# A change to a kernel

A Trainium2 kernel in raw Bass. Each change is traced through the code before it is run; then its result is given, and at the end why.

## The inputs

From the reference program:

~~~python
D_MODEL = 1024
BATCH = 1
SEQ = 128
DEPTH = 1
DEC_BATCH = 1
DEC_SEQ = 2048
PAST_LEN = 128
GRID_W = 64
D_MIX = D_MODEL
D_ATT = D_MIX // 2
D_CONV = D_MIX - D_ATT
HEAD_DIM = 64
V_DIM = 2 * HEAD_DIM
N_ATT_HEADS = D_ATT // V_DIM
CONV_W = 3
ROPE_FREQS = HEAD_DIM // 4
ROPE_BASE = 10000.0
Q_BLOCK = 128
EPS = 1e-6
SPLITS = (D_ATT, D_ATT, D_ATT, D_ATT, D_CONV, D_CONV, D_CONV, D_CONV)
D_IN = sum(SPLITS)
kernel_name = "hymba_diffattn_shortconv_dit_step"
_drawn_inputs = setup_inputs
def setup_inputs(seed: int = 0) -> dict:
    key = jax.random.key(seed)
    ks = jax.random.split(key, 20)
    f = jnp.float32
    nrm = lambda k, s, sc: jax.random.normal(k, s, f) * sc
    return {
        "x_prompt": nrm(ks[0], (BATCH, SEQ, D_MODEL), 1.0),
        "x_sample": nrm(ks[1], (DEC_BATCH, DEC_SEQ, D_MODEL), 1.0),
        "cache_k": nrm(ks[2], (DEC_BATCH, DEPTH, PAST_LEN, N_ATT_HEADS, 2, HEAD_DIM), 1.0),
        "cache_v": nrm(ks[3], (DEC_BATCH, DEPTH, PAST_LEN, N_ATT_HEADS, V_DIM), 1.0),
        "c": nrm(ks[4], (DEC_BATCH, D_MODEL), 1.0),
        "c_ctx": nrm(ks[5], (D_MODEL,), 1.0),
        "norm_w": 1.0 + nrm(ks[6], (DEPTH, D_MODEL), 0.02),
        "w_ada": nrm(ks[7], (DEPTH, D_MODEL, 3 * D_MODEL), 0.5 * D_MODEL ** -0.5),
        "b_ada": nrm(ks[8], (DEPTH, 3 * D_MODEL), 0.02),
        "w_in": nrm(ks[9], (DEPTH, D_MODEL, D_IN), D_MODEL ** -0.5),
        "q_norm_w": 1.0 + nrm(ks[10], (DEPTH, HEAD_DIM), 0.02),
        "k_norm_w": 1.0 + nrm(ks[11], (DEPTH, HEAD_DIM), 0.02),
        "lambda_q1": nrm(ks[12], (DEPTH, HEAD_DIM), 0.1),
        "lambda_k1": nrm(ks[13], (DEPTH, HEAD_DIM), 0.1),
        "lambda_q2": nrm(ks[14], (DEPTH, HEAD_DIM), 0.1),
        "lambda_k2": nrm(ks[15], (DEPTH, HEAD_DIM), 0.1),
        "subln_w": 1.0 + nrm(ks[16], (DEPTH, V_DIM), 0.02),
        "conv_w": nrm(ks[17], (DEPTH, CONV_W, D_CONV), CONV_W ** -0.5),
        "conv_b": nrm(ks[18], (DEPTH, D_CONV), 0.02),
        "w_out": nrm(ks[19], (DEPTH, D_MIX, D_MODEL), D_MIX ** -0.5),
    }
def setup_inputs(seed=0):
    import zlib
    import numpy as np
    out = dict(_drawn_inputs(seed))
    spreads = {}
    factors = {'cache_k': 8.0,
     'cache_v': 8.0,
     'norm_w': 2.843,
     'q_norm_w': 8.0,
     'k_norm_w': 2.739,
     'lambda_q1': 8.0,
     'lambda_k1': 4.597,
     'lambda_q2': 64.0,
     'lambda_k2': 8.0,
     'subln_w': 64.0,
     'conv_b': 26.682}
    for name, (base, spread) in spreads.items():
        noise = np.random.default_rng([zlib.crc32(name.encode()), seed]).standard_normal(out[name].shape)
        drawn = base * np.exp(spread * noise) if base else spread * noise
        out[name] = __import__('jax').numpy.asarray(drawn.astype(out[name].dtype))
    for name, factor in factors.items():
        out[name] = (out[name] * factor).astype(out[name].dtype)
    return out
~~~

## The kernel

This version passes the check below. Parts that the changes do not touch are left out, as marked.

~~~python
import math
from contextlib import ExitStack
import numpy as np
import concourse.bass as bass
from concourse import mybir
F32 = mybir.dt.float32
F32R = mybir.dt.float32r
ALU = mybir.AluOpType
ACT = mybir.ActivationFunctionType
AX = mybir.AxisListType
P = 128
D = 1024
DJ = D // P
SAMPLE, PROMPT, CACHE = 2048, 128, 128
T = SAMPLE + PROMPT
KEYS = SAMPLE + CACHE
KCOLS = KEYS + PROMPT
H = 4
HD = 64
N = 512
NG = -(-T // N)
GW = -(-T // (NG * 64)) * 64
GROUPS = [(g * GW, min(GW, T - g * GW)) for g in range(NG)]
# ... lines 24 to 26 left out
XGROUPS = [(g * XG, XG) for g in range(SAMPLE // XG)] + [(SAMPLE, PROMPT)]
XN = len(XGROUPS)
KT = KEYS // P
TILES = T // P
# ... lines 31 to 34 left out
CV = 5
CV_UNITS = CV * NG
QT = SAMPLE // P
NORM_AT = {2: 0, 4: 1, 5: 2, 6: 3}
ITS = H * QT // 4
TGROUPS = [(0, 4), (4, 4), (8, 4), (12, 4), (16, 1)]
# ... lines 41 to 48 stand in the diff
    if isinstance(value, int) and value <= 0:
        return
    eng.wait_ge(sem, value)
def hymba_layer(nc, a):
    spill = {}
    for name, shape in (("k", [H, 2, P, KCOLS]), ("q", [H, 2, P, T]), ("v", [H, P, TILES, P]),
                        ("ga", [H, P, T]), ("cv", [H, 2, P, T]), ("att", [H, P, T])):
        spill[name] = nc.dram_tensor(f"spill_{name}", shape, F32, kind="Internal").ap()
    ctx = ExitStack()
    with ctx:
        def sb(name, shape, dt=F32, c=ctx):
            return c.enter_context(nc.sbuf_tensor(name, shape, dt))
        def sem(name):
            return ctx.enter_context(nc.semaphore(name))
        ps = ctx.enter_context(nc.psum_tensor("ps", [P, 8, N], F32))
        cst = sb("cst", [P, 3, P])
        ident, ones, blk = cst[:, 0], cst[:, 1], cst[:, 2]
        small = sb("small", [P, 67])
        norm_w, qk_w, subln = small[:, 0:8], small[:, 8:10], small[:, 10:11]
# ... lines 68 to 88 stand in the diff
                wad = sb("wad", [P, 4, 4, DJ, P], F32, mctx)
# ... lines 90 to 97 stand in the diff
                qx = sb("qx", [P, 8, N], F32, qctx)
            w = sb("w", [P, 5, 2, DJ, P], F32R, actx)
            raw = sb("raw", [P, 2, DJ, P], F32, actx)
            scr = sb("scr", [P, 8000], F32, actx)
        with ExitStack() as bctx:
# ... lines 103 to 106 left out
            with ExitStack() as kctx:
                sb("kpad", [P, P], F32, kctx)
                kp = sb("kp", [P, H, T], F32R, kctx)
# ... lines 110 to 158 left out
        gcb = scr[:, g0:g0 + T]
        def useq(tg):
            c0, n = GROUPS[tg]
            return [(ub, c0, slice(0, n))] if tg < TG else [(ub, c0, slice(0, SPLIT)), (up, 0, slice(SPLIT, n))]
        def behind(tg):
            return (GROUPS[tg][0] - 1 if tg else 0), (T if tg == TG else GROUPS[tg][0] + GROUPS[tg][1] - 1)
        def useq_behind(tg):
            c0, c1 = behind(tg)
            return [(ub, c0, slice(0, c1 - c0))] if tg < TG else \
                [(ub, c0, slice(0, SAMPLE - c0)), (up, 0, slice(SAMPLE - c0, c1 - c0))]
        s_const = sem("s_const")
        s_x = [sem(f"s_x{i}") for i in range(2)]
        s_wada = [sem(f"s_wada{i}") for i in range(4)]
# ... lines 172 to 180 stand in the diff
        mod_cp = sem("mod_cp")
        mod_tr = sem("mod_tr")
        s_raw2 = [sem(f"s_raw2{i}") for i in range(2)]
# ... lines 184 to 193 left out
        mod_ch = sem("mod_ch")
        sq_ready = sem("sq_ready")
        sum_mm = sem("sum_mm")
        std_ready = sem("std_ready")
        rstd_ready = sem("rstd_ready")
        xn_ready = sem("xn_ready")
        h32_ready = sem("h32_ready")
        hhi_ready = sem("hhi_ready")
        hlo_ready = sem("hlo_ready")
        w_hi = sem("w_hi")
        w_lo = sem("w_lo")
# ... lines 205 to 273 left out
        CHUNKS = 32
        QKC, CVC = 4, 12
# ... lines 276 to 281 left out
        def v_tiles(g):
            return range(max(0, 2 * g - 3), 2 * g - 1) if g < XN else range(2 * g - 3, TILES)
        def trbank(g):
            cnt = TGROUPS[g][1]
            return ps[:, 5 + g % 2, 0:cnt * P] if g < 4 else ps[:, 4, 2 * P:(2 + cnt) * P]
        @block.sync
        def _(sp):
            def load_w(c, buf):
                sp.dma_start(raw[:, buf], a["w_in"][c]).then_inc(s_raw[buf], 16)
            sp.dma_start(cst[:], a["cst"]).then_inc(s_const, 16)
            sp.dma_start(small[:], a["small"]).then_inc(s_const, 16)
            sp.dma_start(lamv[:], a["lam"]).then_inc(s_const, 16)
# ... lines 294 to 304 stand in the diff
            def load_xs(g):
                c0, n = XGROUPS[g]
                sp.dma_start(xbuf(g), a["xT"][:, :, c0:c0 + n]).then_inc(s_x[g % 2], 16)
# ... lines 308 to 313 left out
            load_w(0, 0)
            load_w(1, 1)
# ... lines 316 to 323 left out
            for hl, src in ((0, vhi), (1, vlo)):
                sp.dma_start(spill["k"][:, hl, :, T:KCOLS].rearrange("h p t -> p h t"),
                             src.rearrange("p (h t) -> p h t", h=H)).then_inc(stored, 16)
# ... lines 327 to 339 stand in the diff
                    load_xs(g + 1)
# ... lines 341 to 350 stand in the diff
                    sp.wait_ge(hlo_ready, XN)
                    sp.dma_start(scr[:, 0:2 * T], a["rope"]).then_inc(s_rope, 16)
                for t in v_tiles(g):
# ... lines 354 to 357 left out
            for h in range(H):
                for u in range(QK_UNITS):
                    c0, n = GROUPS[u % NG]
                    if u == 2:
                        sp.wait_ge(w_lo, 6 + 2 * h)
                        load_w(7 + 2 * h, 1)
                    if u == 7:
                        sp.wait_ge(w_lo, 7 + 2 * h)
                        load_w(8 + 2 * h, 0)
# ... lines 367 to 371 left out
                    for hl, src in ((0, qhi), (1, qlo)):
                        sp.dma_start(dst[h, hl, :, c0:c0 + n], src[u % 2][:, 0:n]).then_inc(q_stored[u % 2], 16)
# ... lines 374 to 391 left out
            def load_prompt():
                for head in range(H):
                    for hl in range(2):
                        for ver in range(2):
                            half = HD * (hl ^ ver)
                            sp.dma_start(f32(qp[half:half + HD, ver, 2 * head:2 * head + 2]),
                                         spill["q"][head, hl, :, SAMPLE:T].rearrange("(m d) t -> d m t", m=2))\
                                .then_inc(s_p, 16)
                        sp.dma_start(f32(kp[HD * hl:HD * hl + HD, head, 0:2 * P].rearrange("p (m t) -> p m t", m=2)),
                                     spill["k"][head, hl, :, SAMPLE:T].rearrange("(m d) t -> d m t", m=2))\
# ... lines 402 to 407 stand in the diff
                for hl, src in ((0, chi), (1, clo)):
                    sp.dma_start(spill["cv"][f, hl, :, c0:c1], src[:, 0:c1 - c0]).then_inc(stored, 16)
            def first_keys(k0, k1, c0, done):
                for hl in range(2):
                    sp.dma_start(f32(kb[HD * hl:HD * hl + HD, 0, :, k0:k1]),
                                 spill["k"][0, hl, :, c0:c0 + k1 - k0].rearrange("(m d) t -> d m t", m=2)).then_inc(done, 16)
            for f in range(H):
                c = CVC + CV * f
                for tg in range(NG):
                    c0, n = GROUPS[tg]
                    if tg == 0:
                        sp.wait_ge(w_lo, c + 2)
# ... lines 420 to 431 stand in the diff
                    if not (f == H - 1 and tg == TG):
                        store_conv(f, tg)
                    if f == H - 1 and tg < TG:
# ... lines 435 to 438 left out
                                sp.wait_ge(q_stored[i], 32 * H * QK_UNITS // 2)
                        sp.wait_ge(z_mm, CV0 + CV_UNITS * f + CV * (tg + 1))
# ... lines 441 to 448 stand in the diff
            first_keys(SAMPLE, KEYS, T, s_k)
            load_q(3, 0, 3 * P)
# ... lines 451 to 456 left out
            def load_wo(n):
                wait(sp, c_wlo, n - 1)
                sp.dma_start(worw[:, n % 2], a["w_out"][n]).then_inc(c_raw[n % 2], 16)
            def load_att(tg):
                c0, n = GROUPS[tg]
                wait(sp, c_lo, 4 * tg)
# ... lines 463 to 470 left out
            def load_mix(tg):
                c0, n = GROUPS[tg]
                par = tg % 2
                wait(sp, o_mm, DJ * (tg - 1))
# ... lines 475 to 477 left out
            def load_x(tg):
                c0, n = GROUPS[tg]
                par = tg % 2
                wait(sp, o_used, DJ * (tg - 1))
# ... lines 482 to 523 left out
        def _(pool):
            pool.memset(sc[:], 0.0).then_inc(sc_zero, 1)
# ... lines 526 to 528 left out
            def qk_unit(h, u, unit=True, lo=True):
                k = QK_UNITS * h + u
                b = u % 2
                if unit:
                    n = GROUPS[u % NG][1]
                    t1, t2 = qt1[b][:, 0:n], qt2[b][:, 0:n]
                    cols = slice(GROUPS[u % NG][0], GROUPS[u % NG][0] + n)
# ... lines 536 to 538 left out
                    wait(pool, q_hi, k - 1)
                    wait(pool, q_lo, k - 1)
                    pool.tensor_tensor(t1, qzn[b][:, 0:n], cosT[:, cols], ALU.mult).then_inc(p_t1, 1)
                    pool.wait_ge(sh_ready, k + 1)
                    pool.tensor_tensor(t2, t2, sinT[:, cols], ALU.mult).then_inc(p_t2, 1)
                    pool.wait_ge(p_t1, 1 + k + 1)
                    pool.wait_ge(p_t2, k + 1)
                    pool.tensor_tensor(t1, t1, t2, ALU.add).then_inc(zr_ready, 1)
# ... lines 547 to 563 left out
            def factors(n, t):
                b = t % 2
                pool.wait_ge(rden_done, n + 1)
                pool.tensor_tensor(stt[:, b, 6, 2:4], stt[:, b, 6, 0:2], lamc[:, :], ALU.mult).then_inc(rl_done, 1)
# ... lines 568 to 578 left out
                for i, (k0, k1) in enumerate(((1024, 1536), (1536, KEYS))):
                    pool.wait_ge(e1_done, 3 * n + 1 + 2 * i)
                    pool.wait_ge(e0_done, 3 * n + 1 + 2 * i)
                    add = pool.tensor_tensor(e0[:, t, k0:k1], e0[:, t, k0:k1], e1[:, b, k0:k1], ALU.add)
                add.then_inc(a1_ready, 1)
            for t in range(4):
                factors(t, t)
            with pool.Fori(1, ITS) as it:
                for t in range(4):
                    factors(4 * it + t, t)
        @block.tensor
        def _(pe):
            def spread(g):
                pe.wait_ge(dg_ready, g + 1)
                wait(pe, xn_ready, g - 1)
# ... lines 594 to 606 stand in the diff
                mm.then_inc(z_mm, 1)
            pe.wait_ge(s_const, 48)
            def mod_turn(hf):
                pe.wait_ge(mod_cp, hf + 1)
                for i in range(4 * hf, 4 * hf + 4):
                    mm = pe.matmul(ps[:, 7, 2 * i:2 * i + 2], modr[:, i * P:(i + 1) * P], sel[:], start=True, stop=True)
                mm.then_inc(mod_tr, 1)
            def columns(out, rhs_of):
                for j in range(DJ):
# ... lines 616 to 633 stand in the diff
                pe.wait_ge(s_wada[hf], 16)
                columns(ps[:, hf, :], lambda j: wad[:, hf, :, j, :]).then_inc(mod_mm, 1)
                if hf > 0:
                    mod_turn(hf - 1)
                if hf == 2:
                    spread(0)
            mod_turn(3)
            for g in range(XN):
# ... lines 642 to 657 stand in the diff
                wait(pe, std_ready, XN + k - 1)
                pe.matmul(ps[:, 5 + (XN + u) % 2, 0:n], blk, qsq[u % 2][:, 0:n], start=True, stop=True)\
                    .then_inc(sum_mm, 1)
            def qk_unit(h, u, last=True):
                c0, n = GROUPS[u % NG]
                k = QK_UNITS * h + u
                if u % NG == 0:
                    pe.wait_ge(w_lo, QKC + 2 * h + u // NG + 1)
                pe.wait_ge(z_used, QK0 + k - 4)
                passes(ps[:, (QK0 + u) % BANKS, 0:n], lambda l, j: w[:, 4 if u < NG else 0, l, j, :],
                       lambda r, j: hT[:, r, j, c0:c0 + n])
                if last:
                    qk_sums(k - 1, (u - 1) % QK_UNITS)
            for u in range(QK_UNITS):
                qk_unit(0, u, last=u > 0)
            with pe.Fori(1, H) as h:
# ... lines 674 to 676 left out
            with pe.Fori(0, H) as f:
                for tg in range(NG):
                    c0, n = GROUPS[tg]
                    for s in range(CV):
                        if tg == 0:
                            pe.wait_ge(w_lo, CVC + CV * f + s + 1)
                        pe.wait_ge(z_used, CV0 + CV_UNITS * f + CV * tg + s - 4)
                        passes(ps[:, (CV0 + s) % BANKS, 0:n], lambda l, j: w[:, CV_SLOT[s], l, j, :],
                               lambda r, j: hT[:, r, j, c0:c0 + n])
            def prompt_scores():
                pe.wait_ge(s_p, 16 * 6 * H)
                for m in range(2 * H):
                    for ver in range(2):
                        mm = pe.matmul(ps[:, 5 + m // 4, (m % 4) * P:(m % 4 + 1) * P], qp[:, ver, m],
                                       kp[:, m // 2, (m % 2) * P:(m % 2 + 1) * P],
                                       start=(ver == 0), stop=(ver == 1))
                mm.then_inc(pr_mm, 1)
            def prompt_transposes():
                pe.wait_ge(pr_v, 7)
                for h in range(H):
                    mm = pe.transpose(ps[:, 7, h * P:(h + 1) * P], ap_[:, h * P:(h + 1) * P], ident)
                mm.then_inc(pr_mm, 1)
            def prompt_product():
                pe.wait_ge(pr_a, 2)
                pe.wait_ge(s_vp, 16)
                for h in range(H):
                    mm = pe.matmul(ps[:, 7, h * P:(h + 1) * P], vp[:, h], atp[:, h], start=True, stop=True)
                mm.then_inc(pr_mm, 1)
            def transposes(n, t, g):
                j0, cnt = TGROUPS[g]
# ... lines 707 to 712 left out
                if g == 1:
                    wait(pe, t_dve, n)
                else:
                    wait(pe, t_act, {0: 4 * n - 1, 2: 4 * n + 1, 3: 4 * n + 2, 4: 4 * n}[g])
                for i in range(cnt):
                    mm = pe.transpose(trbank(g)[:, i * P:(i + 1) * P], e0[:, t, (j0 + i) * P:(j0 + i + 1) * P], ident)
                mm.then_inc(t_mm, 1)
            def product(b, half, part):
                js = (range(0, 9), range(9, KT))[half]
                cut = (0, 0, 1, 5, 9) if half == 0 else (0, 2, 4, 6, 8)
                for i in range(cut[part], cut[part + 1]):
                    mm = pe.matmul(ps[:, 7, b * 2 * P:(b + 1) * 2 * P], vb[:, js[i]], at[:, b, js[i], :],
                                   start=(half == 0 and i == 0), stop=(half == 1 and i == len(js) - 1))
                if part == 3:
                    mm.then_inc(pv_mm, 1)
            def scores(it, t, out, m, k0, k1):
                for ver in range(2):
                    for c0 in range(k0, k1, N):
# ... lines 731 to 733 left out
                        mm = pe.matmul(out[:, c0 - k0:c1 - k0], qb[:, t, ver, m], keys, start=(ver == 0), stop=(ver == 1))
                return mm
            def step(it, t, sc=True, tr=True, tr_last=True, pv=True):
                n = 4 * it + t
                for p in range(4):
                    if sc:
# ... lines 740 to 747 left out
                        wait(pe, exp_done, 4 * n + p - 1)
# ... lines 749 to 754 left out
                    if pv:
                        half = t % 2
                        b = t // 2
                        if p == 1 - half:
                            pe.wait_ge(s_v[half], (32 if half else 16) * ((it + 3) // 4))
                            if half == 0:
                                pe.wait_ge(t_act, 4 * (n - 3) + 3)
                                wait(pe, att_evac, 2 * it - (2 if t == 0 else 1))
# ... lines 763 to 768 left out
                    if sc and p == 1:
                        wait(pe, expc_done, n)
                        wait(pe, t_act, 4 * (n - S_TR))
# ... lines 772 to 803 left out
            def out_half(tg, o, half):
# ... lines 805 to 818 left out
                for i, (l, r) in enumerate(((0, 0), (0, 1), (1, 0))):
                    for j in range(H):
                        mm = pe.matmul(ps[:, k % 4, 0:n], wo[:, o, l, j + H * (1 - half)], part[:, r, j, 0:n],
                                       start=(half == 0 and i == 0 and j == 0),
                                       stop=(half == 1 and i == 2 and j == H - 1))
                if half:
                    mm.then_inc(o_mm, 1)
# ... lines 826 to 842 left out
        def _(act):
            act.wait_ge(s_const, 48)
            act.wait_ge(sc_zero, 1)
            act.activation(sc[:, :, 0:2], c_in.rearrange("p (j v) -> p j v", v=2), ACT.Silu).then_inc(sc_ready, 1)
            act.wait_ge(lam_ch, 2)
            act.activation(lamt[:, 2:4], lamt[:, 0:2], ACT.Exp).then_inc(lam_e, 1)
            def w_split(c, buf, slot, ordinal):
                act.wait_ge(s_raw[buf], 16 * ordinal)
                act.activation(w[:, slot, 0], raw[:, buf], ACT.Copy).then_inc(w_hi, 1)
            def v_hi(t):
# ... lines 853 to 857 left out
                act.activation(vout[t % 2], ps[:, t % BANKS, :], ACT.Copy).then_inc(z_used, 1)
            def x_square(g):
                act.wait_ge(s_xt, 16 * (g + 1))
                for i in range(XGROUPS[g][1] // P):
                    sq = act.activation(xt[:, i], xt[:, i], ACT.Square, accum_out=xss[:, g, i:i + 1])
                sq.then_inc(sq_ready, 1)
# ... lines 864 to 874 stand in the diff
                act.activation(xsd[:, g, 0:m], xss[:, g, 0:m], ACT.Sqrt, scale=1.0 / D, bias=eps[:]).then_inc(std_ready, 1)
            act.wait_ge(zr_ready, 1)
            x_square(0)
            x_root(0)
            act.wait_ge(s_craw, 16)
            act.activation(r32(vhi), craw[:], ACT.Copy).then_inc(hi_ready, 1)
            for hf in range(4):
                mod_copy(hf)
            for c in range(4):
                if c < 2:
                    w_split(c, c, c, 1)
                else:
                    act.wait_ge(s_raw2[c - 2], 16)
                    act.activation(w[:, c, 0], raw2[:, c - 2], ACT.Copy).then_inc(w_hi, 1)
            for g in range(XN):
# ... lines 890 to 893 left out
                if g == 0:
                    act.wait_ge(mod_ch, 3)
                for j in range(DJ):
# ... lines 897 to 915 stand in the diff
            for i in range(2):
                act.wait_ge(v_stored[i], 16 * ((TILES + 1 - i) // 2))
            act.wait_ge(aux_stored, 16)
            def qk_unit(h, u, sq=True, root=True, hi=True):
                k = QK_UNITS * h + u
                b = u % 2
                if sq:
                    n = GROUPS[u % NG][1]
                    act.wait_ge(z_mm, QK0 + k + 1)
                    act.wait_ge(sum_mm, XN + k - 1)
                    act.activation(qsq[b][:, 0:n], ps[:, (QK0 + u) % BANKS, 0:n], ACT.Square).then_inc(sq_ready, 1)
                if root:
                    n = GROUPS[(u - 1) % NG][1]
                    act.wait_ge(sum_mm, XN + k)
                    act.wait_ge(z_used, QK0 + k - 2)
                    act.activation(qrs[1 - b][:, 0:n], ps[:, 5 + (XN + u - 1) % 2, 0:n], ACT.Sqrt,
                                   scale=1.0 / HD, bias=eps[:]).then_inc(std_ready, 1)
# ... lines 933 to 938 left out
                if hi:
# ... lines 940 to 943 left out
                    act.activation(r32(qhi[b][:, 0:n]), qt1[b][:, 0:n], ACT.Copy).then_inc(q_hi, 1)
            for u in range(QK_UNITS):
                qk_unit(0, u, root=u > 0, hi=u > 1)
            with act.Fori(1, H) as h:
                for u in range(QK_UNITS):
                    qk_unit(h, u)
            w_split(CVC + 1, 1, CV_SLOT[1], 6)
# ... lines 951 to 953 left out
            def conv(f, last):
                for s in range(2, CV):
                    act.wait_ge(z_mm, CV0 + CV_UNITS * f - 4 + s)
                    w_split(0, CV_RAW[s], CV_SLOT[s], {2: 7 + 3 * f, 3: 7 + 2 * f, 4: 8 + 3 * f}[s])
                for tg in range(NG):
                    n = GROUPS[tg][1]
                    for s in range(2):
# ... lines 961 to 974 stand in the diff
            def prompt_hi():
                act.wait_ge(pr_mm, 2)
                act.activation(atp[:].rearrange("p h t -> p (h t)"), ps[:, 7, :], ACT.Copy).then_inc(pr_a, 1)
            def prompt_out():
                act.wait_ge(pr_mm, 3)
                act.activation(pro[:], ps[:, 7, :], ACT.Copy).then_inc(pr_a, 1)
                act.wait_ge(pr_a, 3)
                act.dma_start(spill["att"][:, :, SAMPLE:T].rearrange("h p t -> p h t"),
                              pro[:].rearrange("p (h t) -> p h t", h=H)).then_inc(aux_stored, 16)
            def wo_hi(n):
                act.wait_ge(c_raw[n % 2], 16 * (n // 2 + 1))
                act.activation(wo[:, n, 0], worw[:, n % 2], ACT.Copy).then_inc(c_whi, 1)
            def tr_act(n, t, g):
                j0, cnt = TGROUPS[g]
                act.wait_ge(t_mm, 5 * n + g + 1)
                if g == 0 and t % 2 == 0:
                    wait(act, pv_mm, n - 2)
                act.activation(at[:, t // 2, j0:j0 + cnt, (t % 2) * P:(t % 2 + 1) * P],
                               trbank(g).rearrange("p (j q) -> p j q", j=cnt), ACT.Copy).then_inc(t_act, 1)
            def att_out(it, t):
                pb = 1 if t == 0 else 0
                act.wait_ge(pv_mm, 4 * it + t - S_PV)
                wait(act, att_stored[pb], 16 * (it - (2 if t == 0 else 1)))
                act.activation(atto[:, pb], ps[:, 7, pb * 2 * P:(pb + 1) * 2 * P], ACT.Copy).then_inc(att_evac, 1)
# ... lines 999 to 1012 left out
            def step(it, t, sc=True, tr=True, tr_last=True, out=True, scale=True, after=False):
                n = 4 * it + t
                b = t % 2
                for p in range(4):
# ... lines 1017 to 1019 left out
                    if sc and p == 3:
                        act.wait_ge(mxc_done, n + 1)
                        wait(act, a1_ready, n - 1)
# ... lines 1023 to 1028 left out
                    if sc:
                        act.wait_ge(mx_done, 4 * n + p + 1)
                        if p == 0:
                            wait(act, t_mm, 5 * (n - 3))
                        if p == 2:
                            wait(act, a_ready, n - 1)
# ... lines 1035 to 1056 left out
            def square(tg, h):
# ... lines 1058 to 1061 left out
                wait(act, c_y1, k - 3)
# ... lines 1063 to 1070 left out
            def mix_hi(tg, h):
# ... lines 1072 to 1074 left out
                wait(act, o_mm, DJ * (tg - 1))
                act.activation(mixa[tg % 2][:, 0, h, 0:n], cy[:, k % 2, 0:n], ACT.Copy).then_inc(c_hi, 1)
# ... lines 1077 to 1107 left out
        def _(dve):
# ... lines 1109 to 1114 left out
            dve.tensor_scalar(sublns[:], subln, 1.0 - LAM_INIT, None, ALU.mult).then_inc(lam_ch, 1)
            dve.tensor_scalar(qks[:, 0:1], qk_w[:, 0:1], HD ** -0.5, None, ALU.mult).then_inc(lam_ch, 1)
# ... lines 1117 to 1120 left out
            dve.tensor_scalar(lamc[:, 1:2], lamt[:, 4:5], -LAM_INIT, None, ALU.add).then_inc(lam_ch, 1)
# ... lines 1122 to 1125 left out
            def w_split(c, buf, slot, src=raw):
                dve.wait_ge(w_hi, c + 1)
                dve.tensor_tensor(w[:, slot, 1], src[:, buf], f32(w[:, slot, 0]), ALU.subtract).then_inc(w_lo, 1)
            def x_recip(g):
                m = XGROUPS[g][1] // P
                dve.wait_ge(std_ready, g + 1)
                dve.reciprocal(xrs[:, g, 0:m], xsd[:, g, 0:m]).then_inc(rstd_ready, 1)
                dve.wait_ge(rstd_ready, g + 1)
                wait(dve, sum_mm, g - 1)
                for i in range(m):
                    dm = dve.tensor_scalar(dg[:, g % 2, i], ident, xrs[:, g, i:i + 1], None, ALU.mult)
                dm.then_inc(dg_ready, 1)
            def normalize(g):
                n = XGROUPS[g][1]
                dve.wait_ge(s_x[g % 2], 16 * (g // 2 + 1))
                dve.wait_ge(sum_mm, g + 1)
# ... lines 1142 to 1154 stand in the diff
            dve.wait_ge(mod_tr, 4)
            dve.tensor_tensor(mod[:, 0:16], ps[:, 7, 0:32].rearrange("p (n v) -> p n v", v=2),
                              b_ada[:, 0:16].rearrange("p (n o) -> p n o", o=1).to_broadcast([P, 16, 2]), ALU.add)\
                .then_inc(mod_ch, 1)
            dve.wait_ge(mod_ch, 1)
            dve.tensor_scalar(mult[:], mod[:, 8:16], 1.0, None, ALU.add).then_inc(mod_ch, 1)
            dve.wait_ge(mod_ch, 2)
            dve.tensor_tensor(mult[:], mult[:], norm_w.rearrange("p (n o) -> p n o", o=1).to_broadcast([P, DJ, 2]),
                              ALU.mult).then_inc(mod_ch, 1)
# ... lines 1164 to 1166 left out
            for g in range(XN):
                c0, n = XGROUPS[g]
                x = xbuf(g)
                dve.wait_ge(h32_ready, g + 1)
                dve.tensor_copy(hT[:, 0, :, c0:c0 + n], x).then_inc(hhi_ready, 1)
# ... lines 1172 to 1187 stand in the diff
                comp = 1 - u // NG
                k = QK_UNITS * h + u
                b = u % 2
                rs, zn = qrs[b][:, 0:n], qzn[b][:, 0:n]
                dve.wait_ge(std_ready, XN + k + 1)
                dve.reciprocal(rs, rs).then_inc(rstd_ready, 1)
                dve.wait_ge(rstd_ready, XN + k + 1)
                wait(dve, p_t1, k)
                wait(dve, sh_ready, k - 1)
                dve.scalar_tensor_tensor(zn, ps[:, (QK0 + u) % BANKS, 0:n], qks[:, comp:comp + 1], rs,
                                         ALU.mult, ALU.mult).then_inc(z_used, 1)
                wait(dve, zr_ready, k)
# ... lines 1200 to 1228 left out
            def conv_gate(f, tg):
# ... lines 1230 to 1232 left out
                dve.tensor_tensor(cc_[:, 0:c1 - c0], cc_[:, 0:c1 - c0], gcb[:, c0:c1], ALU.mult).then_inc(cvc, 1)
# ... lines 1234 to 1245 left out
            def conv_group(f, tg):
                for i in range(3):
                    conv_tap(f, tg, i)
# ... lines 1249 to 1254 stand in the diff
                for s in range(2, CV):
                    w_split(CVC + CV * f + s, CV_RAW[s], CV_SLOT[s])
                for tg in range(NG):
                    c0, n = GROUPS[tg]
                    z0 = CV0 + CV_UNITS * f + CV * tg
                    z = [ps[:, (CV0 + s) % BANKS, 0:n] for s in range(CV)]
                    dve.wait_ge(sig_ready, 2 * (NG * f + tg) + 1)
                    dve.wait_ge(aux_stored, 16 * (1 + H) + 16 * (NG * f + tg))
                    dve.tensor_tensor(gs[:, 0:n], z[0], sig[:, 0, 0:n], ALU.mult).then_inc(z_used, 1)
                    dve.wait_ge(sig_ready, 2 * (NG * f + tg) + 2)
                    g = gcb[:, c0:c0 + n]
                    dve.tensor_tensor(g, z[1], sig[:, 1, 0:n], ALU.mult).then_inc(z_used, 1)
                    dve.wait_ge(z_mm, z0 + 3)
                    dve.wait_ge(z_used, z0 + 2)
                    dve.tensor_tensor(g, z[2], g, ALU.mult).then_inc(z_used, 1)
                    if tg == TG and not last:
                        w_split(CVC + CV * f + CV, 0, CV_SLOT[0])
                    dve.wait_ge(z_mm, z0 + 4)
                    dve.tensor_copy(ccs[:, 0:n], z[3]).then_inc(z_used, 1)
                    dve.wait_ge(z_mm, z0 + 5)
                    dve.wait_ge(z_used, z0 + 4)
                    for seq, o, cols in useq(tg):
                        um = dve.tensor_tensor(seq[:, o + 1:o + 1 + cols.stop - cols.start], z[4][:, cols], ccs[:, cols],
                                               ALU.mult)
                    um.then_inc(z_used, 1)
                    if tg == TG and not last:
                        w_split(CVC + CV * f + CV + 1, 1, CV_SLOT[1])
                    dve.wait_ge(z_used, z0 + 5)
                    if tg == 0:
# ... lines 1284 to 1293 stand in the diff
            def wide(x):
                return x.rearrange("p (m o) -> p m o", o=1).to_broadcast([P, 2 * H, P])
            eh = ep[:].rearrange("p (h m t) -> p h m t", h=H, m=2)
# ... lines 1297 to 1302 left out
            def prompt_den():
                dve.wait_ge(pr_a, 1)
                dve.tensor_reduce(stp[:, 1], maps(ep[:]), AX.X, ALU.add).then_inc(pr_v, 1)
# ... lines 1306 to 1313 left out
            def prompt_scale():
                dve.wait_ge(pr_v, 5)
                dve.tensor_tensor(maps(ep[:]), maps(ep[:]), wide(stp[:, 3]), ALU.mult).then_inc(pr_v, 1)
# ... lines 1317 to 1325 left out
            def tr_dve(n, t):
                j0, cnt = TGROUPS[3]
                dve.wait_ge(t_mm, 5 * n + 4)
                if t % 2 == 0:
                    wait(dve, pv_mm, n - 2)
                dve.tensor_copy(at[:, t // 2, j0:j0 + cnt, (t % 2) * P:(t % 2 + 1) * P],
                                trbank(3).rearrange("p (j q) -> p j q", j=cnt)).then_inc(t_dve, 1)
            def combine(n, t):
                k0, k1 = PIECES[0]
                dve.wait_ge(e1a_done, n + 1)
                dve.scalar_tensor_tensor(e0[:, t, k0:k1], e0[:, t, k0:k1], stt[:, t % 2, 7, 0:1],
                                         e1[:, t % 2, k0:k1], ALU.mult, ALU.add).then_inc(a_ready, 1)
# ... lines 1338 to 1341 left out
            def step(it, t, sc=True, den=True, comb=True, tr_last=True):
                n = 4 * it + t
                b = t % 2
                for p in range(4):
                    m, c = p // 2, p % 2
                    if sc:
                        dve.wait_ge(s_pair, 4 * n + p + 1)
                        if p == 0:
                            wait(dve, coef_done, n - 1)
# ... lines 1351 to 1390 left out
            def norm(tg, h, mine=False):
# ... lines 1392 to 1399 left out
                dve.scalar_tensor_tensor(y, atr[:, h, 0:n], sublns[:], rs, ALU.mult, ALU.mult).then_inc(c_y1, 1)
# ... lines 1401 to 1405 left out
                dve.tensor_tensor(y, y, gar[:, h, 0:n], ALU.mult).then_inc(c_y2, 1)
# ... lines 1407 to 1432 left out
            for tg in range(NG):
                c0, n = GROUPS[tg]
                for o in range(DJ):
# ... lines 1436 to 1439 left out
                    wait(dve, o_st[o % 4], 16 * (2 * tg + o // 4))
# ... lines 1441 to 1467 left out
    return np.stack([np.eye(P, dtype=np.float32), np.ones((P, P), np.float32), blk], axis=1)
def kernel(**inputs):
# ... lines 1470 to 1472 left out
    def cols(v):
        return np.ascontiguousarray(v.reshape(-1, P).T)
    tokens = np.concatenate([x["x_sample"][0], x["x_prompt"][0]], axis=0)
    xT = tokens.T.reshape(DJ, P, T).transpose(1, 0, 2)
    w_in = x["w_in"][0].reshape(DJ, P, 32, P).transpose(2, 1, 0, 3)
# ... lines 1478 to 1483 left out
    small = np.concatenate([
        cols(x["norm_w"][0]), np.tile(x["q_norm_w"][0], 2)[:, None], np.tile(x["k_norm_w"][0], 2)[:, None],
        x["subln_w"][0][:, None],
        np.concatenate([np.concatenate([cols(x["conv_w"][0, i])[:, f:f + 1] for i in range(3)]
                                       + [cols(x["conv_b"][0])[:, f:f + 1]], axis=1) for f in range(4)], axis=1),
        cols(x["b_ada"][0]),
        np.stack([cols(x["c"][0]), cols(x["c_ctx"])], axis=2).reshape(P, 2 * DJ)], axis=1)
# ... lines 1491 to 1497 stand in the diff
        "lam": np.broadcast_to(np.stack([x["lambda_q1"][0], x["lambda_k1"][0], x["lambda_q2"][0], x["lambda_k2"][0]]),
                               (P, 4, HD)),
        "cache_k": x["cache_k"][0, 0].reshape(CACHE, H, P).transpose(1, 2, 0),
        "cache_v": x["cache_v"][0, 0].reshape(CACHE, H * P),
# ... lines 1502 to 1505 left out
    arrays = {f"in_{k}": np.ascontiguousarray(v) for k, v in arrays.items()}
    aps = {k[3:]: nc.dram_tensor(k, v.shape, mybir.dt.from_np(v.dtype), kind="ExternalInput").ap()
           for k, v in arrays.items()}
    for name, shape in (("y", [DJ, P, T]), ("new_k", [H, P, PROMPT]), ("new_v", [P, H * P])):
# ... lines 1510 to 1517 left out
~~~

## The check

Each version is built for the chip and then run in the instruction-level simulator with its race detector on. The run must end, and the outputs must be finite and agree with the reference within bounds. A version can fail by a data race, a semaphore race, a deadlock, NaN or inf, wrong values, a read of memory that it has not written, or a refusal by the build. The simulator fills memory that was never written with NaN and refuses most reads of bytes that still belong to an earlier tile.

## Change 1, to the kernel above

~~~diff
--- before.py
+++ after.py
@@ -41,8 +41,8 @@
 PIECES = [(0, 1024), (1024, SAMPLE), (SAMPLE, KEYS)]
 PARTS = [(1, 1024, 1536), (1, 1536, SAMPLE), (2, SAMPLE, KEYS)]
 S_COMB, S_TR, S_PV, S_OUT = 1, 2, 4, 6
-GATES = [(0, 3), (3, 3), (6, 2)]
-G0 = T - 3 * P
+GATE_ROWS = [(v, o) for v in range(2) for o in range(-1, DJ)]
+GATE_CUT = [0, 5, 9, 14, 18]
 NT = H * QT
 WO0 = 5
 def wait(eng, sem, value):
@@ -68,21 +68,22 @@
         taps, b_ada = small[:, 11:27], small[:, 27:51]
         c_in = small[:, 51:67]
         eps = sb("eps", [P, 1])
-        sc = sb("sc", [P, DJ, 32])
         sel = sb("sel", [P, 2])
         xss = sb("xss", [P, XN, 2])
         xsd = sb("xsd", [P, XN, 2])
         xrs = sb("xrs", [P, XN, 2])
-        modg = sb("modg", [P, 3 * P])
         mod = sb("mod", [P, 24, 2])
         mult = sb("mult", [P, DJ, 2])
-        lamv = sb("lamv", [P, 4, HD])
-        lamj = sb("lamj", [P, 2, HD])
         lamt = sb("lamt", [P, 6])
         lamc = sb("lamc", [P, 2])
         sublns = sb("sublns", [P, 1])
         qks = sb("qks", [P, 2])
         tick = sb("tick", [P, 1])
+        with ExitStack() as ectx:
+            sc = sb("sc", [P, DJ, 32], F32, ectx)
+            lamv = sb("lamv", [P, 4, HD], F32, ectx)
+            lamj = sb("lamj", [P, 2, HD], F32, ectx)
+        cb = sb("cb", [P, D])
         cw = sb("cw", [P, 4])
         with ExitStack() as actx:
             with ExitStack() as mctx:
@@ -90,8 +91,6 @@
                 raw2 = sb("raw2", [P, 2, DJ, P], F32, mctx)
                 modr = sb("modr", [P, 16 * P], F32, mctx)
                 craw = sb("craw", [P, H * P], F32, mctx)
-            with ExitStack() as gctx:
-                wga = sb("wga", [P, 2, DJ, T], F32, gctx)
             hT = sb("hT", [P, 2, DJ, T], F32R, actx)
             with ExitStack() as qctx:
                 sb("pad2", [P, 2, 2, DJ, P], F32, qctx)
@@ -172,9 +171,8 @@
         s_gate = [sem(f"s_gate{i}") for i in range(2)]
         sc_zero = sem("sc_zero")
         sel_ready = sem("sel_ready")
-        gate_mm = sem("gate_mm")
-        gate_cp = sem("gate_cp")
-        gate_tr = sem("gate_tr")
+        g_sig = sem("g_sig")
+        g_done = sem("g_done")
         s_xt = sem("s_xt")
         dg_ready = sem("dg_ready")
         s_raw = [sem(f"s_raw{i}") for i in range(2)]
@@ -294,11 +292,6 @@
             def load_ada(hf):
                 sp.dma_start(wad[:, hf], a["w_ada"][4 * hf:4 * hf + 4].rearrange("n p j c -> p n j c"))\
                     .then_inc(s_wada[hf], 16)
-            def load_gate(i):
-                n0, cnt = GATES[i]
-                for k in range(cnt):
-                    sp.dma_start(wga[:, i % 2, :, G0 + k * P:G0 + (k + 1) * P], a["w_ada"][16 + n0 + k])\
-                        .then_inc(s_gate[i % 2], 16)
             def load_xt(g):
                 c0, n = XGROUPS[g]
                 sp.dma_start(xt[:, 0:n // P], a["xtok"][c0:c0 + n].rearrange("(i p) d -> p i d", p=P)).then_inc(s_xt, 16)
@@ -327,13 +320,8 @@
             sp.wait_ge(mod_cp, 4)
             sp.wait_ge(mod_tr, 4)
             sp.wait_ge(w_lo, 4)
-            load_gate(0)
-            load_gate(1)
             sp.wait_ge(sq_ready, 2)
             load_xt(2)
-            for c in range(4, 6):
-                sp.wait_ge(w_lo, c - 3)
-                load_w(c, c % 2)
             for g in range(1, XN + 1):
                 if g + 1 < XN:
                     sp.wait_ge(hlo_ready, g)
@@ -341,10 +329,9 @@
                 if g + 2 < XN:
                     sp.wait_ge(sq_ready, g + 2)
                     load_xt(g + 2)
-                if g == 2:
-                    sp.wait_ge(gate_mm, 1)
-                    load_gate(2)
-                if g == 4:
+                if 2 <= g <= 3:
+                    load_w(g + 2, g % 2)
+                if g == 5:
                     sp.wait_ge(w_lo, 5)
                     load_w(6, 0)
                 if g == XN:
@@ -402,6 +389,16 @@
                             .then_inc(s_p, 16)
             def load_prompt_v():
                 sp.dma_start(vp[:], spill["v"][:, :, TILES - 1].rearrange("h p e -> p h e")).then_inc(s_vp, 16)
+            def load_gate(i):
+                f = next(f for f in range(H) if i < GATE_CUT[f + 1])
+                r = i - GATE_CUT[f]
+                if r < 2:
+                    sp.wait_ge(w_lo, CVC + CV * (f + 1))
+                else:
+                    sp.wait_ge(g_done, i - 1)
+                v, o = GATE_ROWS[i]
+                src = a["c_rows"][:, v] if o < 0 else a["w_gate"][o]
+                sp.dma_start(raw[:, r % 2].rearrange("p j t -> p (j t)"), src).then_inc(s_gate[r % 2], 16)
             def store_conv(f, tg):
                 c0, c1 = behind(tg)
                 sp.wait_ge(cvc, 4 + 6 * (NG * f + tg) + 6)
@@ -420,12 +417,19 @@
                         load_w(c + 3, 1)
                         sp.wait_ge(w_lo, c + 3)
                         load_w(c + 4, 0)
-                        if f + 1 < H:
-                            sp.wait_ge(w_lo, c + 5)
-                            load_w(c + 5, 0)
-                            load_w(c + 6, 1)
+                        load_gate(GATE_CUT[f])
+                        load_gate(GATE_CUT[f] + 1)
                     sp.wait_ge(z_used, CV0 + CV_UNITS * f + CV * tg + 1)
                     sp.dma_start(spill["ga"][f, :, c0:c0 + n], gs[:, 0:n]).then_inc(aux_stored, 16)
+                    if tg == 1:
+                        load_gate(GATE_CUT[f] + 2)
+                    if tg == 2:
+                        for i in range(GATE_CUT[f] + 3, GATE_CUT[f + 1]):
+                            load_gate(i)
+                    if tg == 3 and f + 1 < H:
+                        sp.wait_ge(g_done, GATE_CUT[f + 1])
+                        load_w(c + 5, 0)
+                        load_w(c + 6, 1)
                     if tg == TG and f + 1 < H:
                         sp.wait_ge(w_lo, c + 6)
                         load_w(c + 7, 0)
@@ -441,8 +445,8 @@
                         first_keys(c0, c0 + n, c0, s_k0 if tg < TG - 1 else s_k)
                         if tg > 0:
                             load_q(tg - 1, 0, (tg - 1) * P)
-                        if tg == 1:
-                            sp.wait_ge(w_lo, CHUNKS)
+                        if tg == 3:
+                            sp.wait_ge(g_done, GATE_CUT[H])
                             load_prompt()
             sp.wait_ge(z_mm, ALL)
             first_keys(GROUPS[TG][0], SAMPLE, GROUPS[TG][0], s_k)
@@ -594,13 +598,15 @@
                 for i in range(XGROUPS[g][1] // P):
                     mm = pe.matmul(ps[:, 5 + g % 2, i * P:(i + 1) * P], ones, dg[:, g % 2, i], start=True, stop=True)
                 mm.then_inc(sum_mm, 1)
-            def passes(out, slot_of, rhs_of, parts=None, ready=0):
+            def passes(out, slot_of, rhs_of, parts=None, ready=0, factors=None):
                 todo = [(0, 0), (0, 1), (1, 0)]
                 for i, (l, r) in enumerate(todo):
                     if parts and i in (0, 2):
                         pe.wait_ge(parts[i // 2], ready)
                     if parts and ready == 1 and i < 2:
                         pe.wait_ge((w_hi, w_lo)[i], 4)
+                    if factors and i == 2:
+                        spread(factors)
                     for j in range(DJ):
                         mm = pe.matmul(out, slot_of(l, j), rhs_of(r, j),
                                        start=(i == 0 and j == 0), stop=(i == 2 and j == DJ - 1))
@@ -616,18 +622,6 @@
                     q = 32 * (j % 4)
                     mm = pe.matmul(out[q:q + 32], sc[:, j], rhs_of(j), start=(j < 4), stop=(j >= 4))
                 return mm
-            def gate_chunk(i):
-                cnt = GATES[i][1]
-                pe.wait_ge(s_gate[i % 2], 16 * (cnt + 3 * (i // 2)))
-                pe.wait_ge(mod_ch, 3 + i if i else 1)
-                columns(ps[:, 7, 0:cnt * P], lambda j: wga[:, i % 2, j, G0:G0 + cnt * P]).then_inc(gate_mm, 1)
-            def gate_turn(i):
-                n0, cnt = GATES[i]
-                pe.wait_ge(gate_cp, i + 1)
-                for k in range(cnt):
-                    mm = pe.matmul(ps[:, 7, 2 * (n0 + k):2 * (n0 + k) + 2], modg[:, k * P:(k + 1) * P], sel[:],
-                                   start=True, stop=True)
-                mm.then_inc(gate_tr, 1)
             pe.wait_ge(sc_ready, 1)
             pe.wait_ge(sel_ready, 1)
             for hf in range(4):
@@ -642,16 +636,10 @@
                 for t in range(2 * g, min(2 * g + 2, TILES)):
                     wait(pe, z_used, t - 4)
                     passes(ps[:, t % BANKS, :], lambda l, j: hT[:, l, j, t * P:(t + 1) * P],
-                           lambda r, j: w[:, 0:4, r, j, :], (hhi_ready, hlo_ready) if t == 2 * g else None, g + 1)
-                    if t == 0:
-                        spread(1)
-                    elif t == 1 or g > 0 and t == 2 * g and g + 2 < XN:
-                        spread(g + 2)
-                    if 1 <= g <= 3:
-                        if t == 2 * g:
-                            gate_chunk(g - 1)
-                        else:
-                            gate_turn(g - 1)
+                           lambda r, j: w[:, 0:4, r, j, :], (hhi_ready, hlo_ready) if t == 2 * g else None, g + 1,
+                           g + 1 if t in (0, 2) else None)
+                    if t >= 3 and t % 2 == (1 if t == 3 else 0) and (t + 3) // 2 < XN:
+                        spread((t + 3) // 2)
             def qk_sums(k, u):
                 n = GROUPS[u % NG][1]
                 pe.wait_ge(sq_ready, XN + k + 1)
@@ -864,11 +852,6 @@
             def mod_copy(hf):
                 act.wait_ge(mod_mm, hf + 1)
                 act.activation(modr[:, hf * N:(hf + 1) * N], ps[:, hf, :], ACT.Copy).then_inc(mod_cp, 1)
-            def gate_copy(i):
-                n0, cnt = GATES[i]
-                act.wait_ge(gate_mm, i + 1)
-                wait(act, gate_tr, i)
-                act.activation(modg[:, 0:cnt * P], ps[:, 7, 0:cnt * P], ACT.Copy).then_inc(gate_cp, 1)
             def x_root(g):
                 m = XGROUPS[g][1] // P
                 act.wait_ge(sq_ready, g + 1)
@@ -897,19 +880,17 @@
                     hm = act.activation(xbuf(g)[:, j], xbuf(g)[:, j], ACT.Identity,
                                         scale=mult[:, j, v:v + 1], bias=mod[:, j, v:v + 1])
                 hm.then_inc(h32_ready, 1)
+                if g < 2:
+                    x_square(g + 1)
+                    x_root(g + 1)
                 for t in tiles[:-1]:
                     v_hi(t)
-                if g == 0:
-                    x_square(1)
-                    x_root(1)
-                if g + 2 < XN:
+                if 1 <= g < XN - 2:
                     x_square(g + 2)
                     x_root(g + 2)
-                if 2 <= g <= 4:
-                    gate_copy(g - 2)
                 for t in tiles[-1:]:
                     v_hi(t)
-                if g == 1:
+                if g == 3:
                     w_split(4, 0, 4, 2)
             for t in v_tiles(XN):
                 v_hi(t)
@@ -961,14 +942,18 @@
                         act.wait_ge(z_mm, CV0 + CV_UNITS * f + CV * tg + s + 1)
                         act.wait_ge(z_used, CV0 + CV_UNITS * f + CV * (tg - 1) + s + 1)
                         act.activation(sig[:, s, 0:n], ps[:, (CV0 + s) % BANKS, 0:n], ACT.Sigmoid).then_inc(sig_ready, 1)
+                    if tg == 0 and f % 2 == 0:
+                        i = GATE_CUT[f]
+                        act.wait_ge(s_gate[0], 16 * sum(1 for e in range(H) for r in range(GATE_CUT[e + 1] - GATE_CUT[e])
+                                                        if r % 2 == 0 and GATE_CUT[e] + r <= i))
+                        wait(act, g_done, i)
+                        act.activation(cb[:], raw[:, 0].rearrange("p j t -> p (j t)"), ACT.Sigmoid).then_inc(g_sig, 1)
                 if not last:
                     w_split(0, 0, CV_SLOT[0], 9 + 3 * f)
                     act.wait_ge(z_mm, CV0 + CV_UNITS * f + CV_UNITS - 3)
                     w_split(0, 1, CV_SLOT[1], 8 + 2 * f)
-            conv(0, False)
-            with act.Fori(1, H - 1) as f:
-                conv(f, False)
-            conv(H - 1, True)
+            for f in range(H):
+                conv(f, f == H - 1)
             def prompt_exp():
                 act.wait_ge(pr_v, 2)
                 act.activation(ep[:], ep[:], ACT.Exp).then_inc(pr_a, 1)
@@ -1142,13 +1127,6 @@
                 x = xbuf(g)
                 dve.tensor_tensor(x, x, ps[:, 5 + g % 2, 0:n].rearrange("p (o t) -> p o t", o=1).to_broadcast([P, DJ, n]),
                                   ALU.mult).then_inc(xn_ready, 1)
-            def gate_add(i):
-                n0, cnt = GATES[i]
-                dve.wait_ge(gate_tr, i + 1)
-                cols = slice(16 + n0, 16 + n0 + cnt)
-                dve.tensor_tensor(mod[:, cols], ps[:, 7, 2 * n0:2 * (n0 + cnt)].rearrange("p (n v) -> p n v", v=2),
-                                  b_ada[:, cols].rearrange("p (n o) -> p n o", o=1).to_broadcast([P, cnt, 2]), ALU.add)\
-                    .then_inc(mod_ch, 1)
             x_recip(0)
             for c in range(2):
                 w_split(c, c, c)
@@ -1172,16 +1150,14 @@
                 dve.wait_ge(hhi_ready, g + 1)
                 dve.tensor_tensor(hT[:, 1, :, c0:c0 + n], x, f32(hT[:, 0, :, c0:c0 + n]), ALU.subtract)\
                     .then_inc(hlo_ready, 1)
-                if g == 0:
-                    x_recip(1)
+                if g < 2:
+                    x_recip(g + 1)
                 if g + 1 < XN:
                     normalize(g + 1)
-                if g + 2 < XN:
+                if 1 <= g < XN - 2:
                     x_recip(g + 2)
-                if g == 1:
+                if g == 3:
                     w_split(4, 0, 4)
-                if 2 <= g <= 4:
-                    gate_add(g - 2)
             dve.wait_ge(lam_ch, 7)
             def qk_unit(h, u):
                 n = GROUPS[u % NG][1]
@@ -1249,6 +1225,20 @@
                 conv_gate(f, tg)
                 conv_hi(f, tg)
                 conv_lo(f, tg)
+            def gate_row(i):
+                f = next(f for f in range(H) if i < GATE_CUT[f + 1])
+                r = i - GATE_CUT[f]
+                v, o = GATE_ROWS[i]
+                rows = raw[:, r % 2].rearrange("p j t -> p (j t)")
+                if o < 0:
+                    dve.wait_ge(g_sig, v + 1)
+                    dve.tensor_tensor(cb[:], cb[:], rows, ALU.mult).then_inc(g_done, 1)
+                else:
+                    dve.wait_ge(s_gate[r % 2], 16 * sum(1 for e in range(H) for q in range(GATE_CUT[e + 1] - GATE_CUT[e])
+                                                        if q % 2 == r % 2 and GATE_CUT[e] + q <= i))
+                    dve.wait_ge(g_done, i)
+                    dve.tensor_tensor_reduce(rows, rows, cb[:], 1.0, 0.0, ALU.mult, ALU.add,
+                                             mod[:, 16 + o, v:v + 1]).then_inc(g_done, 1)
             def conv(f, last):
                 dve.wait_ge(cvc, 4 + 6 * NG * f)
                 dve.tensor_copy(cw[:, 0:4], taps[:, bass.ds(4 * f, 4)]).then_inc(tapped, 1)
@@ -1284,10 +1274,16 @@
                         dve.wait_ge(tapped, f + 1)
                     if not (last and tg == TG):
                         conv_group(f, tg)
-            conv(0, False)
-            with dve.Fori(1, H - 1) as f:
-                conv(f, False)
-            conv(H - 1, True)
+                    for i in ([0], [1, 2], range(3, GATE_CUT[f + 1] - GATE_CUT[f]), [], [])[tg]:
+                        gate_row(GATE_CUT[f] + i)
+                    if last and tg == 3:
+                        dve.wait_ge(g_done, GATE_CUT[H])
+                        dve.tensor_tensor(mod[:, 16:24], mod[:, 16:24],
+                                          b_ada[:, 16:24].rearrange("p (n o) -> p n o", o=1).to_broadcast([P, DJ, 2]),
+                                          ALU.add).then_inc(mod_ch, 1)
+            for f in range(H):
+                conv(f, f == H - 1)
+            dve.wait_ge(mod_ch, 4)
             def maps(x):
                 return x.rearrange("p (m t) -> p m t", m=2 * H)
             scores_p = maps(ps[:, 5:7, :].rearrange("p c n -> p (c n)"))
@@ -1491,7 +1487,9 @@
     arrays = {
         "xT": xT,
         "xtok": tokens,
-        "w_ada": x["w_ada"][0].reshape(DJ, P, 24, P).transpose(2, 1, 0, 3),
+        "w_ada": x["w_ada"][0][:, 0:2 * D].reshape(DJ, P, 16, P).transpose(2, 1, 0, 3),
+        "w_gate": x["w_ada"][0][:, 2 * D:].T.reshape(DJ, P, D),
+        "c_rows": np.broadcast_to(np.stack([x["c"][0], x["c_ctx"]]), (P, 2, D)),
         "w_in": w_in[order],
         "w_out": x["w_out"][0].reshape(DJ, P, DJ, P).transpose(2, 1, 0, 3),
         "small": small,
~~~

### Trace

1. Hunks in order.
- Constants: `GATES`, `G0` become `GATE_ROWS` (18 rows) and `GATE_CUT`.
- SBUF: `sc`, `lamv`, `lamj` move into a closed `ectx`; `modg` goes, `cb` [P,1024] comes.
- `wga` is removed.
- Semaphores: `gate_mm/cp/tr` go, `g_sig`, `g_done` come.
- SP: the `load_gate` into `wga` goes; `load_w(4,0)`, `load_w(5,1)` move to g=2,3, and chunk 6 to g=5.
- SP conv: new `load_gate` into `raw`; `load_w(c+5..6)` moves to tg 3; `load_prompt` moves to tg 3.
- PE: `passes` gains `factors`; `gate_chunk`/`gate_turn` go; the calls of `spread` (`dg`, banks 5 and 6, `sum_mm`) are rescheduled.
- ACT: `gate_copy` goes; `x_square`/`x_root` and `w_split(4)` are moved; a Sigmoid into `cb`; Fori unrolled.
- DVE: `gate_add` goes; `x_recip` is reordered; `gate_row` and a bias add into `mod[:,16:24]` are new; Fori unrolled.
- Host: `w_ada` cut to 16 blocks; `w_gate`, `c_rows` are added.

2. Space. Removed from the base: `modg` 1536 bytes and `sc`+`lamv`+`lamj` 1024+1024+512 = 2560 bytes, so 4096. Added: `cb` 1024*4 = 4096. The later tensors keep their base; `cb` simply reuses those bytes. `cb` is first written in conv f=0, after z_mm counts that follow every matmul that reads `sc`. The net is zero bytes.

3. Gate rows. v=0 gives rows 0..8, v=1 rows 9..17. The cuts give 5, 4, 5, 4 rows. Rows 0 and 9 have o=-1 and fall at r=0 of f=0 and f=2, which matches ACT's `f % 2 == 0`. DVE runs r=0 at tg 0, r=1,2 at tg 1, the rest at tg 2. For f=0 SP issues row 2 at tg 1 after `g_done` 1, rows 3 and 4 at tg 2 after 2 and 3; DVE has reached 3 by the end of tg 1. SP's wait for 5 at tg 3 is met at the end of DVE's tg 2. No cycle among these.

4. Is `raw` free when a gate row lands? `sp.wait_ge(w_lo, CVC + CV * (f + 1))` is 17 for f=0, so chunks 12..16 are split. Chunk 17 enters only after `g_done` 5. For f=3 `load_prompt` waits for `g_done` 18. Whether `kb` or `qb`, written earlier in f=3, lie over `raw` depends on left-out allocations.

5. Head of the V phase on ACT and DVE. ACT g=0 squares group 1 and takes its root before any `v_hi`; DVE g=0 then runs `x_recip(1)`, `normalize(1)`. PE t=0 runs `spread(1)` before its third pass, needing `dg_ready` 2. That arrives without PE's tile 0 being complete. The accumulation of tile 0 is in bank 0 and the spread in bank 6, so the interleaving leaves the group's written-bits alone.

6. Enumerate the new spreads. XN = 9: `xss` holds two tiles of 128 per group, so 2048/256 + 1. Inside `passes`: `g + 1 if t in (0, 2) else None` gives spread(1) at t=0 and, with g=1, spread(2) at t=2. After `passes`: `if t >= 3 and t % 2 == (1 if t == 3 else 0) and (t + 3) // 2 < XN`. At t=3: 3%2 = 1, 6//2 = 3, spread(3). At t=4: 4%2 = 0, 7//2 = 3, spread(3) again. At t=6: 9//2 = 4, spread(4). At t=8: 5; t=10: 6; t=12: 7; t=14: 8; t=16: 9, not below XN. So group 3 is spread twice.
The removed code gave 1, 2, 3 at t=0, 1, 2 and then 4 at t=4, 5 at t=6: once each, and one group earlier from t=4 on.

7. Is the first spread(3) reachable? DVE g=1 runs `x_recip(2)`, `normalize(2)` (sum_mm 3, given by spread(2) at t=2), `x_recip(3)`. ACT g=1 squares groups 2 and 3; SP issues `load_xt(3)` after `sq_ready` 3, which group 2's square gives. So `dg_ready` reaches 4, and spread(3) at t=3 makes sum_mm 4. No deadlock precedes t=4.

8. What orders the second spread(3), at t=4? Its waits are `pe.wait_ge(dg_ready, g + 1)` = 4 and `wait(pe, xn_ready, g - 1)` = 2. Both are old values: xn_ready 2 means groups 0 and 1 normalized. It writes `ps[:, 5 + g % 2, ...]`, bank 6. The reader of bank 6 is DVE's `normalize(3)`, in the g=2 trip, right after `hlo_ready` becomes 3; its waits are s_x[1] and sum_mm 4, already given at t=3. PE at t=4 waits for `hlo_ready` 3 before its second pass (parts[1] is taken at i == 2, with `hhi_ready` at i == 0), which comes before `normalize(3)` in DVE's order. Could some other wait on PE cover xn_ready 4? `wait(pe, z_used, t - 4)` asks for 0, and `hhi_ready` 3 is older still. Nothing printed does. PE rewrites bank 6 while DVE reads 2048 values per partition out of it. The Trainium skill's PSUM page says that TensorE writing and VectorE reading one bank and quadrant together is a collision, and that the hardware does not arbitrate; equal bytes do not excuse it.

9. Consequences for the count. After the duplicate sum_mm is 5 although group 4 was never spread. `normalize(4)`, in DVE's g=3 trip, waits for `sum_mm` 5 and passes. spread(4) follows t=6, whose last pass needs `hlo_ready` 4, raised just before `normalize(4)`. So DVE reads bank 5 with group 2's factors still in it, or during the new write: a second unordered pair, and wrong scales too. The same shift holds for later groups, and `qk_sums` counts from XN are one ahead as well.

10. Semaphore kind. All increments of `sum_mm` come from PE matmuls in program order, so the early passing of a wait is not two engines' increments competing; the fault shows on the memory.

11. Remaining places. `tensor_tensor_reduce` writes `mod[:, 16 + o, v:v+1]`, an SBUF column per row, all 16 covered before the bias add, which waits for `g_done` 18. `mod_ch` goes 3 to 4 and DVE waits for 4. These stand, but run long after step 8.

12. Weighing. The first fault met is the duplicate spread(3): an unordered PE write of bank 6 against DVE's read in `normalize(3)`. It follows from integer arithmetic and exists on every schedule, since no wait joins the pair. Wrong values from step 9 come later. A data race on PSUM is expected to be reported.

Verdict before the run: it fails with a data race (chance of passing: 4 in 100).

### Result

The version failed with a data race.

~~~text
PsumBankConflict: PSUM bank conflict (core 0): PE WRITE(ps) and the earlier DVE READ(ps) both use PSUM bank 6, partitions 0-31, and nothing orders them: the earlier instruction is DVE instruction #40 and engine PE is only synchronized with DVE instructions through #39.
Prior Instruction I-7043 : DVE TensorTensor wait:S[sum_mm]>=4 out=[dt.float32@scr_set+2048:[[8000, 128], [1, 2048]]] in=[dt.float32@scr_set+2048:[[8000, 128], [1, 2048]], dt.float32@ps_set+3072:[[4096, 128], [0, 8], [1, 256]]] op=AluOpType.mult  update:S[xn_ready]++1
Current Instruction I-1747 :  PE Matmult wait:S[xn_ready]>=2 out=[dt.float32@ps_set+3072:[[4096, 128], [1, 128]]] in=[dt.float32@scr_set+6400:[[8000, 128], [1, 128]], dt.float32@cst_set+128:[[384, 128], [1, 128]]] start_tensor_calc=True stop_tensor_calc=True tile_size=(128, 128) tile_position=(0, 0) 
~~~

## Trying a fix

Step 8 found it: PE's Matmult waiting for xn_ready 2 is the second spread(3), rewriting bank 6, while DVE's TensorTensor waiting for sum_mm 4 is normalize(3). A repair must spread each group once, group 4 already at t=4, which also mends step 9's counts.

~~~diff
--- before.py
+++ after.py
@@ -639,6 +639,6 @@
                            lambda r, j: w[:, 0:4, r, j, :], (hhi_ready, hlo_ready) if t == 2 * g else None, g + 1,
                            g + 1 if t in (0, 2) else None)
-                    if t >= 3 and t % 2 == (1 if t == 3 else 0) and (t + 3) // 2 < XN:
-                        spread((t + 3) // 2)
+                    if t >= 3 and t % 2 == (1 if t == 3 else 0) and (t + 4) // 2 < XN:
+                        spread((t + 4) // 2)
             def qk_sums(k, u):
                 n = GROUPS[u % NG][1]
~~~

The calls now give group 3 at t=3, then 4 to 8 at t=4, 6, 8, 10, 12, and 9 is excluded at t=14, so sum_mm ends at XN. spread(4) needs dg_ready 5 and xn_ready 3; both come from DVE trips g=1 and g=2, without tile 5. Deadlock looks unlikely. The larger risk is the gate rows, which run much later and rest on left-out placements of kb and qb. Chance of passing: 77 in 100.

The patched version passed the check.

The pass confirms that one spread for each group clears the report and that no deadlock shows; the patched version was not run on a chip. The patch cures the fault and adds no wait. The place t=4 for group 4 is a choice and not a must: step 9's counts ask only that each group is spread once and in order. Spreads 1 to 3 keep the change's new places, and from t=4 the arguments are those of the old code. No other place needs the same mend. The gate rows passed with the rest, but no run tested them alone.

## Why change 1 failed

The rule comes from the message and from the Trainium skill's PSUM page: a TensorE write and a VectorE read in one bank and quadrant must be ordered, since the hardware does not arbitrate. Before the change each group was spread once, so the wait in `spread` for `xn_ready` of g - 1 covered the last reader of its bank. A chip would be harmed (not run).

The trace in hindsight. The trace's forecast was right, for the real cause: step 6 found the duplicate by enumeration and step 8 named the pair reported.

Step 8 has one false phrase: PE waits for `hlo_ready` 3 "before its second pass". The wait stands at i == 2, the third pass; the conclusion is unaffected.

Step 9's second fault is not in the patched version, where spread(4) is the fifth increment of `sum_mm`.

Step 4 left the overlap of `kb` and `qb` with `raw` to left-out allocations. The patched version's pass shows only that the checker finds no fault there.

To carry over. When calls on a double-buffered PSUM bank are rescheduled by an index formula, list the argument for every trip and check that each group appears exactly once. A duplicate meets its own old waits and puts the ready count one ahead for every later reader.
